# A change to a kernel

A Trainium2 kernel in Tile. Each change is traced through the code before it is run; then its result is given, and at the end why.

## The inputs

From the reference program:

~~~python
D_MODEL = 1024
BATCH = 1
SEQ = 256
DEPTH = 2
GRID_W = 64
CTX_LEN = 256
D_MIX = D_MODEL
N_MIXERS = 4
D_GROUP = D_MIX // N_MIXERS
D_FF = 2816
N_MOD = 9
EPS = 1e-6
POOL_WINDOWS = (2, 4, 8, 16)
POOL_CH = D_GROUP // len(POOL_WINDOWS)
HY_ORDER = 2
HY_SHORT = 3
HY_BANDS = 16
HY_EMB = 1 + 2 * HY_BANDS
HY_FFN = 64
HY_FILTER_CH = HY_ORDER * 2 * D_GROUP
HY_DECAY_MIN = -math.log(1e-2) / 1.5
HY_DECAY_MAX = -math.log(1e-2) / 0.3
GLA_HEADS = 4
GLA_DK = D_GROUP // 2 // GLA_HEADS
GLA_DV = D_GROUP // GLA_HEADS
GLA_QK = GLA_HEADS * GLA_DK
GLA_LOWRANK = 16
GLA_TAU = 16.0
GLA_CHUNK = 64
CONV_WIDTH = 31
COL_K = 0
COL_V = COL_K + GLA_QK
COL_GF = COL_V + D_GROUP
COL_GB = COL_GF + GLA_LOWRANK
COL_Q = COL_GB + GLA_LOWRANK
COL_R = COL_Q + GLA_QK
COL_POOL = COL_R + D_GROUP
COL_HY = COL_POOL + D_GROUP
COL_CONV = COL_HY + 3 * D_GROUP
P_IN = COL_CONV + 2 * D_GROUP
kernel_name = 'hybrid_prefix_diffusion_block'
~~~

The reference program's inputs, by name, type and shape:

~~~text
x: float32 [1, 256, 1024]
c: float32 [1, 1024]
ctx: float32 [1, 256, 1024]
c_ctx: float32 [1024]
ada_w: float32 [2, 1024, 9216]
ada_b: float32 [2, 9216]
ffn1_norm: float32 [2, 1024]
ffn1_wi: float32 [2, 1024, 5632]
ffn1_wo: float32 [2, 2816, 1024]
mix_norm: float32 [2, 1024]
w_in: float32 [2, 1024, 2336]
w_out: float32 [2, 1024, 1024]
pool_w: float32 [2, 4, 64, 64]
pool_scale: float32 [2, 256]
hy_short_w: float32 [2, 3, 768]
hy_short_b: float32 [2, 768]
hy_w1: float32 [2, 33, 64]
hy_b1: float32 [2, 64]
hy_w2: float32 [2, 64, 64]
hy_b2: float32 [2, 64]
hy_w3: float32 [2, 64, 1024]
hy_deltas: float32 [2, 1024]
hy_bias: float32 [2, 2, 256]
gla_gw_f: float32 [2, 16, 128]
gla_gb_f: float32 [2, 128]
gla_gw_b: float32 [2, 16, 128]
gla_gb_b: float32 [2, 128]
gla_norm: float32 [2, 64]
conv_dw_w: float32 [2, 31, 256]
conv_dw_b: float32 [2, 256]
conv_ln_g: float32 [2, 256]
conv_ln_b: float32 [2, 256]
ffn2_norm: float32 [2, 1024]
ffn2_wi: float32 [2, 1024, 5632]
ffn2_wo: float32 [2, 2816, 1024]
final_norm: float32 [1024]
~~~

## The kernel

This version passes the check below. Parts that the changes do not touch are left out, as marked.

~~~python
import math
from contextlib import ExitStack, contextmanager
import numpy as np
import concourse.bass as bass
import concourse.tile as tile
from concourse import mybir
F32 = mybir.dt.float32
F32R = mybir.dt.float32r
I32 = mybir.dt.int32
U8 = mybir.dt.uint8
AF = mybir.ActivationFunctionType
ALU = mybir.AluOpType
AX = mybir.AxisListType
P = 128
D = 1024
KT = D // P
S = 256
FF = 2816
FT = FF // P
EPS = 1e-6
NMOD = 9
P_IN = 2336
C_K, C_V, C_G, C_Q, C_R, C_POOL, C_HY, C_CONV = 0, 128, 384, 416, 544, 800, 1056, 1824
ORDER, NF, DG = 2, 256, 256
CW = 31
TAU = 16.0
QSCALE = 32.0 ** -0.5
MAGIC = 12582912.0
PRE, LATE = 400, 200
TWO_PI_HI = 6.28125
TWO_PI_LO = 2.0 * math.pi - 6.28125
VECS = [("ada_b", 72), ("ffn1_norm", 8), ("mix_norm", 8), ("ffn2_norm", 8), ("final_norm", 8), ("hy_short_w", 18),
        ("hy_short_b", 6), ("pool_scale", 2), ("conv_ln_g", 2), ("conv_ln_b", 2), ("conv_dw_b", 2), ("conv_dw_w", 62),
        ("gla_gb_f", 1), ("gla_gb_b", 1), ("gla_norm", 1)]
GROUPS = [(C_K, 128), (C_G, 160), (C_V, 256), (C_HY, 256), (C_HY + 256, 256), (C_HY + 512, 256),
          (C_CONV + 256, 256), (C_CONV, 256), (C_R, 256), (C_POOL, 256)]
class Builder:
    def __init__(self, ctx, tc, t, out):
        self.tc, self.nc, self.t, self.out = tc, tc.nc, t, out
        self.uid = 0
        pool = lambda name, bufs, **kw: ctx.enter_context(tc.tile_pool(name=name, bufs=bufs, **kw))
# ... lines 42 to 46 left out
        self.tp = pool("tmp", 6)
        self.rawp = pool("raw", 4)
        self.hip = pool("whi", 2)
        self.lop = pool("wlo", 2)
        self.bigp = pool("big", 2)
        self.accp = pool("acc", 2)
        self.psm = pool("psm", 4, space=bass.MemoryType.PSUM)
        self.psa = pool("psa", 4, space=bass.MemoryType.PSUM)
        self.drp = pool("dram", 1, space=bass.MemoryType.DRAM)
        self.consts()
    def nm(self, s):
        self.uid += 1
        return f"{s}_{self.uid}"
    def const(self, shape, dt=F32, name="c"):
        n = self.nm(name)
        return self.cp.tile(shape, dt, tag=n, name=n)
    def small(self, w, dt=F32, tag="sm16"):
        return self.sm.tile([P, w], dt, tag=tag, name=self.nm(tag))
    def h(self, shape=(P, 512), dt=F32, name="h"):
        return self.hp.tile(list(shape), dt, tag="h", name=self.nm(name))
    def tmp(self, shape=(P, 512), dt=F32, name="tmp"):
        return self.tp.tile(list(shape), dt, tag="tmp", name=self.nm(name))
    def big(self, shape, dt=F32, name="big"):
        return self.bigp.tile(list(shape), dt, tag="big", name=self.nm(name))
    def ps(self, shape=(P, 512)):
        return self.psm.tile(list(shape), F32, tag="psm", name=self.nm("psm"))
    def pa(self, shape=(P, 512)):
        return self.psa.tile(list(shape), F32, tag="psa", name=self.nm("psa"))
    @contextmanager
    def prio(self, delta):
        tc = self.tc
        base = tc.cur_priority
        tc.cur_priority = max(0, base + delta)
        start = tc.cur_priority
        yield
        tc.cur_priority = base + tc.cur_priority - start
    def consts(self):
        nc, t = self.nc, self.t
        self.ident = self.const([P, P], name="ident")
        nc.sync.dma_start(out=self.ident, in_=t["k_ident"])
        self.ones = self.const([P, P], name="ones")
        nc.gpsimd.memset(self.ones, 1.0)
        self.blk2 = self.const([P, 2], name="blk2")
        self.maskf = self.const([P, P], U8, name="maskf")
        self.maskb = self.const([P, P], U8, name="maskb")
        self.tneg = self.const([P, 2], name="tneg")
        self.cvec = self.const([P, KT, 2], name="cvec")
    def late_consts(self):
        nc, t = self.nc, self.t
        nc.gpsimd.dma_start(out=self.blk2, in_=t["k_blk2"])
        nc.gpsimd.dma_start(out=self.tneg, in_=t["k_tneg"])
        for src, dst in (("k_maskf", self.maskf), ("k_maskb", self.maskb)):
            m = self.tmp((P, P))
            nc.gpsimd.dma_start(out=m, in_=t[src])
            nc.vector.tensor_copy(dst, m)
    def split(self, hi, lo, src):
        self.nc.scalar.copy(hi, src)
        self.nc.vector.tensor_tensor(lo, src, hi.bitcast(F32), op=ALU.subtract)
    def mm3(self, ps, ah, al, bh, bl, first, last):
        mm = self.nc.tensor.matmul
        mm(ps, lhsT=ah, rhs=bh, start=first, stop=False)
        mm(ps, lhsT=ah, rhs=bl, start=False, stop=False)
        mm(ps, lhsT=al, rhs=bh, start=False, stop=last)
    def rsqrt(self, src, n, scale):
        nc = self.nc
        v = self.small(n)
        nc.vector.tensor_scalar(v, src, scale, EPS, op0=ALU.mult, op1=ALU.add)
        i1 = self.small(n, I32)
        nc.vector.tensor_single_scalar(i1, v.bitcast(I32), 1, op=ALU.logical_shift_right)
        i2 = self.small(n, I32)
        nc.vector.tensor_scalar(i2, i1, -1.0, float(0x5F3759DF), op0=ALU.mult, op1=ALU.add)
        y = i2.bitcast(F32)
        for _ in range(3):
            a = self.small(n)
            nc.vector.scalar_tensor_tensor(a, y, -0.5, y, op0=ALU.mult, op1=ALU.mult)
            b = self.small(n)
            nc.vector.tensor_tensor(b, a, v, op=ALU.mult)
            y2 = self.small(n)
            nc.vector.scalar_tensor_tensor(y2, b, 1.5, y, op0=ALU.add, op1=ALU.mult)
            y = y2
        return y
    def bcast(self, r, ntile):
        nc = self.nc
        ps = self.pa((P, ntile * P))
        dg = self.tmp((P, ntile, P), name="diag")
        for j in range(ntile):
            nc.vector.tensor_scalar(dg[:, j, :], self.ident, r[:, j:j + 1], None, op0=ALU.mult)
        for j in range(ntile):
            nc.tensor.matmul(ps[:, j * P:(j + 1) * P], lhsT=self.ones, rhs=dg[:, j, :], start=True, stop=True)
        return ps
    def vectors(self):
        nc = self.nc
        n = sum(c for _, c in VECS)
        vt = self.const([P, 2, n], name="vec")
        nc.sync.dma_start(out=vt, in_=self.t["vecs"].rearrange("l p n -> p l n"))
        self.vec = []
        for l in range(2):
            v, at = {}, 0
            for name, c in VECS:
                v[name] = vt[:, l, at:at + c]
                at += c
            self.vec.append(v)
    def ada_init(self):
        nc, t = self.nc, self.t
        craw = self.const([P, KT, 2], name="craw")
        nc.sync.dma_start(out=craw, in_=t["cvec"])
        nc.scalar.activation(self.cvec, craw, AF.Silu)
        self.c4 = self.const([P, KT, 4], F32R, name="c4")
        for v in range(2):
            self.split(self.c4[:, :, 2 * v], self.c4[:, :, 2 * v + 1], self.cvec[:, :, v])
        self.sum4 = self.const([4, 2], name="sum4")
        nc.gpsimd.dma_start(out=self.sum4, in_=t["k_sum4"])
        self.mods = [self.const([P, 2, 72], name="mods") for _ in range(2)]
        self.gs = {}
        self.gate = {}
    def ada_load(self, l, slab, half, pool, eng):
        w = pool.tile([P, 4, 512], F32, tag=pool is self.rawp and "raw" or "big", name=self.nm("adaw"))
        eng.dma_start(out=w, in_=self.t["ada_w"][l, slab][:, half * 4:half * 4 + 4])
        return w
    def ada_pe(self, l, slab, pool):
        nc = self.nc
        ps = self.pa((4, 512))
        for half in range(2):
            w = self.ada_load(l, slab, half, pool, nc.sync)
            wh, wl = self.whl((P, 4, 512))
            self.split(wh, wl, w)
            for k in range(4):
                c4 = self.c4[:, half * 4 + k, :]
                nc.tensor.matmul(ps, lhsT=c4, rhs=wh[:, k, :], start=half == 0 and k == 0, stop=False)
                nc.tensor.matmul(ps, lhsT=c4, rhs=wl[:, k, :], start=False, stop=half == 1 and k == 3)
        row = self.tmp((4, 512), name="row")
        nc.scalar.copy(row, ps)
        pt = self.pa((P, 4, 2))
        for j in range(4):
            nc.tensor.matmul(pt[:, j, :], lhsT=row[:, j * P:(j + 1) * P], rhs=self.sum4, start=True, stop=True)
        for v in range(2):
            nc.vector.tensor_tensor(self.mods[l][:, v, slab * 4:slab * 4 + 4], pt[:, :, v],
                                    self.vec[l]["ada_b"][:, slab * 4:slab * 4 + 4], op=ALU.add)
    def ada_group(self, l, chunks, vecs):
        nc = self.nc
        nv, nsl = len(vecs), 2 * len(chunks)
        red = self.redp(nv, nsl * 16)
        for i in range(nsl):
            slab = chunks[0] * 2 + i
            ws = []
            for half in range(2):
                ws.append(self.ada_load(l, slab, half, self.bigp, nc.sync))
            accs = [self.accp.tile([P, 512], F32, tag="acc", name=self.nm("acc")) for _ in vecs]
            for half in range(2):
                for vi, v in enumerate(vecs):
                    acc = accs[vi]
                    for k in range(4):
                        kk = half * 4 + k
                        sc = self.cvec[:, kk, v:v + 1]
                        if kk == 0:
                            nc.vector.tensor_scalar(acc, ws[half][:, k, :], sc, None, op0=ALU.mult)
                        else:
                            nc.vector.scalar_tensor_tensor(acc, ws[half][:, k, :], sc, acc, op0=ALU.mult, op1=ALU.add)
                    if half == 1:
                        tr = self.tmp(name="acct")
                        nc.vector.transpose(tr, acc)
                        nc.vector.tensor_reduce(red[:, vi, i * 16:i * 16 + 16], tr.rearrange("p (c q) -> p c q", q=32),
                                                axis=AX.X, op=ALU.add)
                    yield
        nt = nsl * 4
        ps = self.pa((P, nv, nt))
        sel = self.tmp((P, 4, P), name="sel")
        nc.gpsimd.dma_start(out=sel, in_=self.t["k_sel"].rearrange("p (q m) -> p q m", q=4))
        rv = red.rearrange("p v (n q) -> p q v n", q=4)
        for q in range(4):
            nc.tensor.matmul(ps, lhsT=sel[:, q, :], rhs=rv[:, q], start=q == 0, stop=q == 3)
        c0 = chunks[0] * 8
        for vi, v in enumerate(vecs):
            nc.vector.tensor_tensor(self.mods[l][:, v, c0:c0 + nt], ps[:, vi, :], self.vec[l]["ada_b"][:, c0:c0 + nt], op=ALU.add)
        self.derive(l, chunks, vecs)
        yield
    def redp(self, nv, n):
        nm = self.nm("red")
        return self.sm.tile([P, nv, n], F32, tag="red", name=nm, bufs=2)
    def derive(self, l, chunks, vecs):
        nc = self.nc
        names = {1: "ffn1", 4: "mix", 7: "ffn2"}
        for c in chunks:
            for v in vecs:
                m = self.mods[l][:, v, c * 8:c * 8 + 8]
                if c in names:
                    g = self.const([P, 8], name="gs")
                    nc.vector.scalar_tensor_tensor(g, m, 1.0, self.vec[l][names[c] + "_norm"], op0=ALU.add, op1=ALU.mult)
                    self.gs[l, names[c], v] = g
                elif c in (2, 8):
                    g = self.const([P, 8], name="gt")
                    nc.vector.tensor_scalar(g, m, 0.5, None, op0=ALU.mult)
                    self.gate[l, "ffn1" if c == 2 else "ffn2", v] = g
                elif c == 5:
                    self.gate[l, "mix", v] = m
    def shift(self, l, name, v):
        c = {"ffn1": 0, "mix": 3, "ffn2": 6}[name]
        return self.mods[l][:, v, c * 8:c * 8 + 8]
    def load_x(self):
        self.x = [self.xp.tile([P, 512], F32, tag="x", name=self.nm("x")) for _ in range(KT)]
        for m in range(KT):
            self.nc.sync.dma_start(out=self.x[m], in_=self.t["xt"][m])
            self.sumsq(m, 0, 512)
    def sumsq(self, m, lo, n):
        nc = self.nc
        sq = self.tmp((P, n), name="sq")
        nc.scalar.activation(sq, self.x[m][:, lo:lo + n], AF.Square)
        if m == 0:
            self.ss = [sq]
        elif m < KT - 1:
            nc.vector.tensor_tensor(self.ss[0], self.ss[0], sq, op=ALU.add)
        else:
            self.ss.append((lo, n, sq))
    def rstd(self, lo, n):
        nc = self.nc
        ps = self.pa((P, n // P))
        last, off = next((q, lo - a) for a, c, q in self.ss[1:] if a <= lo and lo + n <= a + c)
        for j in range(n // P):
            a = lo + j * P
            nc.tensor.matmul(ps[:, j:j + 1], lhsT=self.ss[0][:, a:a + P], rhs=self.ones[:, 0:1], start=True, stop=False)
            nc.tensor.matmul(ps[:, j:j + 1], lhsT=last[:, off + j * P:off + j * P + P], rhs=self.ones[:, 0:1], start=False, stop=True)
        return self.rsqrt(ps, n // P, 1.0 / D)
    def norm(self, l, name, T):
        nc = self.nc
        yh = [self.yp.tile([P, T], F32R, tag="y", name=self.nm("yh")) for _ in range(KT)]
        yl = [self.yp.tile([P, T], F32R, tag="y", name=self.nm("yl")) for _ in range(KT)]
        for v in range(T // S):
            rb = self.bcast(self.rstd(v * S, S), S // P)
            s = slice(v * S, v * S + S)
            for k in range(KT):
# ... lines 277 to 279 left out
                sh = self.shift(l, name, v)[:, k:k + 1]
                nc.scalar.activation(yh[k][:, s], a, AF.Identity, bias=sh)
                nc.vector.scalar_tensor_tensor(yl[k][:, s], a, sh, yh[k][:, s].bitcast(F32), op0=ALU.add, op1=ALU.subtract)
        return yh, yl
    def load(self, src):
        raw = self.rawp.tile(list(src.shape), F32, tag="raw", name=self.nm("raw"))
        self.nc.sync.dma_start(out=raw, in_=src)
        return raw
    def whl(self, shape):
        return (self.hip.tile(list(shape), F32R, tag="whi", name=self.nm("whi")),
                self.lop.tile(list(shape), F32R, tag="wlo", name=self.nm("wlo")))
    def project(self, m, wh, wl, act, gate, T, last):
        nc = self.nc
        n = len(act)
        parts = [(v * S, S) for v in range(T // S)] if last and m == KT - 1 else [(0, T)]
        for lo, w in parts:
            ps = self.ps((P, w))
            for i, (k, hi, lw) in enumerate(act):
                self.mm3(ps, wh[:, k], wl[:, k], hi[:, lo:lo + w], lw[:, lo:lo + w], i == 0, i == n - 1)
            for v in range(lo // S, (lo + w) // S):
                s = slice(v * S, v * S + S)
                nc.vector.scalar_tensor_tensor(self.x[m][:, s], ps[:, v * S - lo:v * S - lo + S], gate[v][:, m:m + 1],
                                               self.x[m][:, s], op0=ALU.mult, op1=ALU.add)
            if last:
                self.sumsq(m, lo, w)
    def ffn(self, l, name, T, fill):
        nc = self.nc
        wi, wo = self.t[name + "_wi"][l], self.t[name + "_wo"][l]
        yh, yl = self.norm(l, name, T)
        for half, (f0, f1) in enumerate(((0, 12), (12, 22))):
            hs = []
            for f in range(f0, f1):
                wh, wl = self.whl((P, 2 * KT, P))
                self.split(wh, wl, self.load(wi[f]))
                hh, hl = self.h((P, T), F32R, "hh"), self.h((P, T), F32R, "hl")
                for s in [slice(v * S, v * S + S) for v in range(T // S)] if f == 0 else [slice(0, T)]:
                    n = s.stop - s.start
                    pg, pv = self.ps((P, n)), self.ps((P, n))
                    for k in range(KT):
                        self.mm3(pg, wh[:, k, :], wl[:, k, :], yh[k][:, s], yl[k][:, s], k == 0, k == KT - 1)
                    for k in range(KT):
                        self.mm3(pv, wh[:, KT + k, :], wl[:, KT + k, :], yh[k][:, s], yl[k][:, s], k == 0, k == KT - 1)
                    sg = self.tmp((P, n), name="sg")
                    nc.scalar.activation(sg, pg, AF.Silu)
                    nc.vector.tensor_tensor(sg, pv, sg, op=ALU.mult)
                    self.split(hh[:, s], hl[:, s], sg)
                hs.append((f - f0, hh, hl))
                fill()
            n = f1 - f0
            gate = [self.gate[l, name, v] for v in range(T // S)]
            for m in range(KT):
                wh, wl = self.whl((P, n, P))
                self.split(wh, wl, self.load(wo[m][:, f0:f1]))
                self.project(m, wh, wl, hs, gate, T, half == 1)
                if half == 0 or m < KT - 2:
                    fill()
    def spectra(self, l):
        nc, t = self.nc, self.t
        z = self.tmp((33, NF), name="z")
        nc.gpsimd.dma_start(out=z, in_=t["k_z"])
        wt = self.tmp((64, 130), name="hw")
        nc.gpsimd.dma_start(out=wt, in_=t["hy_mlp"][l])
        cur, k = z, 33
        for j in range(2):
            ps = self.pa((64, NF))
            nc.tensor.matmul(ps, lhsT=wt[:k, 64 * j:64 * j + 64], rhs=cur[:k, :], start=True, stop=True)
            a = self.tmp((64, NF), name="arg")
            nc.vector.tensor_scalar(a, ps, wt[:, 128 + j:129 + j], None, op0=ALU.add)
            q = self.tmp((64, NF), name="quo")
            nc.vector.tensor_scalar(q, a, 1.0 / (2.0 * math.pi), MAGIC, op0=ALU.mult, op1=ALU.add)
            nc.vector.tensor_scalar(q, q, MAGIC, None, op0=ALU.subtract)
            nc.vector.scalar_tensor_tensor(a, q, -TWO_PI_HI, a, op0=ALU.mult, op1=ALU.add)
            nc.vector.scalar_tensor_tensor(a, q, -TWO_PI_LO, a, op0=ALU.mult, op1=ALU.add)
            nc.vector.tensor_scalar(a, a, -math.pi, math.pi, op0=ALU.max, op1=ALU.min)
            nxt = self.tmp((64, NF), name="sin")
            nc.scalar.activation(nxt, a, AF.Sin)
            cur, k = nxt, 64
        ht = []
        w3 = [self.h((64, 512), name="w3") for _ in range(2)]
        dl = [self.h((P, 512), name="dl") for _ in range(2)]
        for o in range(2):
            nc.gpsimd.dma_start(out=w3[o], in_=t["hy_w3"][l][:, o * 512:o * 512 + 512])
            nc.gpsimd.dma_start(out=dl[o], in_=t["hy_deltas"][l:l + 1, o * 512:o * 512 + 512].broadcast_to([P, 512]))
            nc.scalar.activation(dl[o], dl[o], AF.Abs)
        for tt in range(2):
            row = []
            for o in range(2):
                ps = self.pa()
                nc.tensor.matmul(ps, lhsT=cur[:, tt * P:(tt + 1) * P], rhs=w3[o], start=True, stop=True)
                dec = self.tmp(name="dec")
                nc.scalar.activation(dec, dl[o], AF.Exp, scale=self.tneg[:, tt:tt + 1])
                hh = self.h(name="filt")
                nc.vector.tensor_tensor(hh, ps, dec, op=ALU.mult)
                row.append(hh)
            ht.append(row)
        nps = self.pa((P, 2, 256))
        for o in range(2):
            i = 0
            for tt in range(2):
                ab = self.tmp(name="abs")
                nc.scalar.activation(ab, ht[tt][o], AF.Abs)
                for dr in range(2):
                    nc.tensor.matmul(nps[:, o, :], lhsT=self.ones, rhs=ab[:, dr * 256:dr * 256 + 256], start=i == 0, stop=i == 3)
                    i += 1
        rinv = self.tmp((P, 2, 256), name="rinv")
        nc.vector.tensor_scalar(rinv, nps, EPS, None, op0=ALU.add)
        nc.vector.reciprocal(rinv, rinv)
        bias = self.h((P, 512), name="hyb")
        nc.gpsimd.dma_start(out=bias, in_=t["hy_bias"][l].rearrange("a b -> (a b)").unsqueeze(0).broadcast_to([P, 512]))
        eo = [[self.h((P, 2, 256), name="eo") for _ in range(2)] for _ in range(2)]
        for tt in range(2):
            for o in range(2):
                f, b = ht[tt][o][:, 0:256], ht[tt][o][:, 256:512]
                if tt == 0:
                    nc.vector.memset(ht[tt][o][0:1, 256:512], 0.0)
                nc.vector.tensor_tensor(eo[0][tt][:, o, :], f, b, op=ALU.add)
                nc.vector.tensor_tensor(eo[1][tt][:, o, :], f, b, op=ALU.subtract)
        for i, name in enumerate(("k_cos", "k_sin")):
            m = self.h((P, 2, NF), name="dft")
            nc.gpsimd.dma_start(out=m, in_=t[name].rearrange("(a p) f -> p a f", p=P))
            for ft in range(2):
                ps = self.pa((P, 2, 256))
                for tt in range(2):
                    nc.tensor.matmul(ps, lhsT=m[:, tt, ft * P:(ft + 1) * P], rhs=eo[i][tt], start=tt == 0, stop=tt == 1)
                sp = self.tmp((P, 2, 256), name="sp")
                nc.vector.tensor_tensor(sp, ps, rinv, op=ALU.mult)
                if i == 0:
                    nc.vector.tensor_tensor(sp, sp, bias.rearrange("p (o c) -> p o c", o=2), op=ALU.add)
                nc.gpsimd.dma_start(out=self.spec[l][i, ft], in_=sp)
    def mix(self, l, last):
        nc, t = self.nc, self.t
        T = S if last else 2 * S
        nq = T // S
        w = t["w_in"][l]
        vec = self.vec[l]
        yh, yl = self.norm(l, "mix", 2 * S)
        self.mh, self.ml = {}, {}
        def fm(wg, c, n, TT, lo=0):
            wh, wl = wg
            ps = self.ps((P, TT - lo))
            for k in range(KT):
                self.mm3(ps[:n], wh[:, k, c:c + n], wl[:, k, c:c + n], yh[k][:, lo:TT], yl[k][:, lo:TT], k == 0, k == KT - 1)
            return ps
        def group(c0, n):
            at = KT * sum(c for _, c in GROUPS[:GROUPS.index((c0, n))])
            with self.prio(-PRE):
                wh, wl = self.whl((P, KT, n))
                self.split(wh, wl, self.load(w[:, at:at + KT * n].rearrange("p (k n) -> p k n", k=KT)))
            return wh, wl
        def tm(wg, tt):
            ps = self.ps((P, 256))
            s = slice(tt * P, tt * P + P)
            for k in range(KT):
                self.mm3(ps, yh[k][:, s], yl[k][:, s], wg[0][:, k, :], wg[1][:, k, :], k == 0, k == KT - 1)
            return ps
        wk, wgq = group(C_K, P), group(C_G, 32 + P)
        kk, gg, qq = self.h(name="k"), self.h((32, 512), name="g"), self.h((P, T), name="q")
        for v in range(2):
            s = slice(v * S, v * S + S)
            nc.scalar.copy(kk[:, s], fm(wk, 0, P, s.stop, s.start))
            nc.scalar.copy(gg[:, s], fm(wgq, 0, 32, s.stop, s.start)[:32])
        nc.scalar.copy(qq, fm(wgq, 32, P, T))
        wg = group(C_V, 256)
        vv = []
        for tt in range(4):
            if tt % 2 == 0:
                v2 = self.h((P, 2, 256), name="v")
            nc.scalar.copy(v2[:, tt % 2, :], tm(wg, tt))
            vv.append(v2[:, tt % 2, :])
        self.gla(l, kk, gg, qq, vv, nq)
        uc = []
        for g in range(3):
            wg = group(C_HY + g * 256, 256)
            for i in range(2):
# ... lines 454 to 457 left out
                sw = vec["hy_short_w"]
                with self.prio(-PRE):
                    nc.scalar.activation(u, pv, AF.Identity, scale=sw[:, 6 + ch:7 + ch], bias=vec["hy_short_b"][:, ch:ch + 1])
                    nc.vector.scalar_tensor_tensor(u[:, :, 1:S], pv[:, :, 0:S - 1], sw[:, ch:ch + 1], u[:, :, 1:S],
                                                   op0=ALU.mult, op1=ALU.add)
                    nc.vector.scalar_tensor_tensor(u[:, :, 0:S - 1], pv[:, :, 1:S], sw[:, 12 + ch:13 + ch], u[:, :, 0:S - 1],
                                                   op0=ALU.mult, op1=ALU.add)
                uc.append(u.rearrange("p s n -> p (s n)"))
        self.hyena(l, uc, nq)
        wg = group(C_CONV + 256, 256)
        wa = group(C_CONV, 256)
        glu = self.big((P, 2, 2, 288), name="glu")
        nc.gpsimd.memset(glu, 0.0)
        for i in range(2):
            pg = fm(wg, i * P, P, T)
            pv = fm(wa, i * P, P, T)
            th = self.tmp((P, T), name="th")
            with self.prio(-PRE):
                nc.scalar.activation(th, pg, AF.Tanh, scale=0.5)
                nc.vector.scalar_tensor_tensor(glu[:, i, :nq, 15:271], th.rearrange("p (s n) -> p s n", n=S), 1.0,
                                               pv.rearrange("p (s n) -> p s n", n=S), op0=ALU.add, op1=ALU.mult)
        wg = group(C_R, 256)
        for i in range(2):
            r = self.h((P, T), name="r")
            with self.prio(-PRE):
                nc.scalar.activation(r, fm(wg, i * P, P, T), AF.Silu)
            self.rr.append(r)
        self.gla_gate(l, nq)
        wg = group(C_POOL, 256)
        up = []
        for tt in range(T // P):
            ps = tm(wg, tt)
            u = self.h((P, 2, 2, P), name="up")
            with self.prio(-PRE):
                nc.gpsimd.memset(u, 0.0)
                pv = ps.rearrange("p (a b c) -> p a b c", a=2, b=2)
                for b in range(2):
                    nc.scalar.copy(u[:, :, b, 64 * b:64 * b + 64], pv[:, :, b, :])
            up.append(u)
        self.pool(l, up, nq)
        cacc = []
# ... lines 499 to 520 left out
    def mixed(self, k, src):
        T = src.shape[1]
        self.mh[k] = self.yp.tile([P, T], F32R, tag="y", name=self.nm("mh"))
        self.ml[k] = self.yp.tile([P, T], F32R, tag="y", name=self.nm("ml"))
        self.split(self.mh[k], self.ml[k], src)
    def conv_norm(self, l, cacc, nq):
        nc = self.nc
        T = nq * S
# ... lines 529 to 539 left out
        ps = self.pa((P, n))
# ... lines 541 to 548 left out
    def hyena(self, l, uc, nq):
        nc, t = self.nc, self.t
        T = nq * S
        def dftm(name):
            m = self.h((P, 2, NF), name="dft")
            nc.sync.dma_start(out=m, in_=t[name].rearrange("(a p) f -> p a f", p=P))
            return m
        fwd = [dftm("k_cos"), dftm("k_sin")]
        inv = [dftm("k_icos"), dftm("k_isin")]
        sp = [[None] * 2 for _ in range(2)]
# ... lines 559 to 562 left out
        def tok(pair):
            res = []
            for tt in range(2):
                ps = self.pa((P, nq, 2, P))
                for s in range(nq):
                    for c in range(2):
                        nc.tensor.transpose(ps[:, s, c, :], pair[c][:, s * S + tt * P:s * S + tt * P + P], self.ident)
                o = self.h((P, nq, 256), name="tok")
                nc.scalar.copy(o, ps.rearrange("p s c n -> p s (c n)"))
                res.append(o)
            return res
# ... lines 574 to 621 left out
    def pool(self, l, up, nq):
        nc, t = self.nc, self.t
        T = nq * S
# ... lines 625 to 643 left out
    def gla(self, l, kk, gg, qq, vv, nq):
        nc, t = self.nc, self.t
        vec = self.vec[l]
        NC = 8
# ... lines 648 to 699 left out
        before = [dict(), dict()]
        fin = [None, None]
        for seq in (1, 0):
            for d in range(2):
                s = fin[d]
                chunks = range(4) if d == 0 else range(3, -1, -1)
                for ci, c in enumerate(chunks):
                    gc = seq * 4 + c
                    before[d][gc] = s
                    if seq == 0 and ci == 3:
                        break
                    tt, off = gc // 2, 64 * (gc % 2)
                    up = self.pa((P, 256))
                    nc.tensor.matmul(up, lhsT=kdt[d][off:off + 64, tt * P:(tt + 1) * P], rhs=vv[tt][off:off + 64, :],
                                     start=True, stop=True)
                    ns = self.stp(name="st")
                    if s is None:
                        nc.vector.tensor_copy(ns, up)
                    else:
                        nc.vector.scalar_tensor_tensor(ns, s, dec[d][:, gc:gc + 1], up, op0=ALU.mult, op1=ALU.add)
                    s = ns
                fin[d] = s
            if seq == 1 and nq == 1:
                continue
            self.gla_read(seq, ke, qbd, vv, before)
        self.rr = []
    def gla_gate(self, l, nq):
# ... lines 727 to 729 left out
        T = nq * S
        n = T // P
        ss = self.pa((P, 2, n, 2))
        for pair in range(2):
            sq = self.tmp((P, T), name="osq")
            nc.scalar.activation(sq, self.ot[pair][:, :T], AF.Square)
            for j in range(n):
                nc.tensor.matmul(ss[:, pair, j, :], lhsT=sq[:, j * P:(j + 1) * P], rhs=self.blk2, start=True, stop=True)
        r = self.rsqrt(ss.rearrange("p a j h -> p (a j h)"), 4 * n, 1.0 / 64.0)
        for pair in range(2):
            rx = self.tmp((P, 2 * n, 64), name="rx")
            nc.vector.tensor_copy(rx, r[:, pair * 2 * n:(pair + 1) * 2 * n].unsqueeze(2).broadcast_to([P, 2 * n, 64]))
            rxf = rx.rearrange("p a b -> p (a b)")
            rb = self.pa((P, T))
            for j in range(n):
                nc.tensor.matmul(rb[:, j * P:(j + 1) * P], lhsT=rxf[:, j * P:(j + 1) * P], rhs=self.ident, start=True, stop=True)
            o = self.ot[pair][:, :T]
            nc.vector.scalar_tensor_tensor(o, o, vec["gla_norm"], rb, op0=ALU.mult, op1=ALU.mult)
            nc.vector.tensor_tensor(o, o, rr[pair], op=ALU.mult)
            self.mixed(4 + pair, o)
    def stp(self, name):
        return self.sm.tile([P, 256], F32, tag="st", name=self.nm(name), bufs=8)
    def gla_read(self, seq, ke, qbd, vv, before):
        nc = self.nc
        if seq == self.nq - 1:
            self.ot = [self.h((P, self.nq * S), name="ot") for _ in range(2)]
        po = [self.pa((P, 2, S)) for _ in range(2)]
        for cp in range(2):
            tt = seq * 2 + cp
            tok = slice(tt * P, tt * P + P)
            am = []
            for d in range(2):
                pm = self.pa((P, 4, P))
                nc.tensor.matmul(pm, lhsT=ke[d][:, tok], rhs=qbd[d][:, :, tok], start=True, stop=True)
                am.append(self.tmp((P, 4, P), name="am"))
                nc.gpsimd.memset(am[d], 0.0)
                nc.vector.copy_predicated(am[d], (self.maskf, self.maskb)[d].unsqueeze(1).broadcast_to([P, 4, P]), pm)
            a = am[0]
            nc.vector.tensor_tensor(a, am[0], am[1], op=ALU.add)
            for pair in range(2):
                hs = slice(2 * pair, 2 * pair + 2)
                hc = slice(pair * P, pair * P + P)
                terms = [(po[pair][:, :, cp * P:cp * P + P], vv[tt][:, hc], a[:, hs, :])]
                for c in (2 * cp, 2 * cp + 1):
                    gc = seq * 4 + c
                    for d in range(2):
                        if before[d][gc] is not None:
                            terms.append((po[pair][:, :, c * 64:c * 64 + 64], before[d][gc][:, hc],
                                          qbd[d][:, hs, gc * 64:gc * 64 + 64]))
                for i, (dst, lh, rh) in enumerate(terms):
                    nc.tensor.matmul(dst, lhsT=lh, rhs=rh, start=i == 0, stop=i == len(terms) - 1)
        for pair in range(2):
            for h2 in range(2):
                nc.scalar.copy(self.ot[pair][64 * h2:64 * h2 + 64, seq * S:(seq + 1) * S], po[pair][64 * h2:64 * h2 + 64, h2, :])
    def finish(self):
        nc = self.nc
        rb = self.bcast(self.rstd(0, S), 2)
        for k in range(KT):
            o = self.h((P, S), name="fin")
            nc.vector.scalar_tensor_tensor(o, self.x[k][:, :S], self.vec[1]["final_norm"][:, k:k + 1], rb, op0=ALU.mult, op1=ALU.mult)
            nc.sync.dma_start(out=self.out[k], in_=o)
    def run(self):
        self.spec = [self.drp.tile([2, 2, P, 512], F32, tag=f"spec{l}", name=f"spec{l}") for l in range(2)]
        self.vectors()
        self.ada_init()
        self.load_x()
        for slab, pool in ((0, self.rawp), (2, self.rawp), (1, self.bigp), (3, self.rawp)):
            self.ada_pe(0, slab, pool)
        self.derive(0, [0, 1], [0, 1])
        self.late_consts()
        with self.prio(LATE):
            self.spectra(0)
        def filler(per, *groups):
            def units():
                for g in groups:
                    yield from self.ada_group(*g)
            g = units()
            acc = [0.0]
            def fill(n=None):
                acc[0] += per if n is None else n
                while acc[0] >= 1.0:
                    acc[0] -= 1.0
                    with self.prio(LATE):
                        if next(g, "end") == "end":
                            acc[0] = -1e9
            return fill
        two = [0, 1]
        fill = filler(1.2, (0, [2], two), (0, [3, 4, 5], two))
        self.ffn(0, "ffn1", 512, fill)
        fill(1e6)
        self.mix(0, False)
        for slab in range(12, 18):
            self.ada_pe(0, slab, self.rawp)
        self.derive(0, [6, 7, 8], two)
        self.spectra(1)
        fill = filler(1.4, (1, [0, 1, 2], two), (1, [3, 4], two))
        self.ffn(0, "ffn2", 512, fill)
        fill(1e6)
        fill = filler(0.6, (1, [5, 6, 7, 8], [0]))
        self.ffn(1, "ffn1", 512, fill)
        fill(1e6)
        self.mix(1, True)
        self.ffn(1, "ffn2", S, lambda: None)
        self.finish()
def _constants():
    f = np.float32
    k = {}
    k["k_ident"] = np.eye(P, dtype=f)
    sel = np.zeros((P, 4, P), f)
    for q in range(4):
        for pb in range(4):
            for c in range(32):
                sel[pb * 32 + c, q, q * 32 + c] = 1
    k["k_sel"] = sel.reshape(P, 4 * P)
    k["k_sum4"] = np.array([[1, 0], [1, 0], [0, 1], [0, 1]], f)
    blk = np.zeros((P, 2), f)
    blk[:64, 0] = 1
    blk[64:, 1] = 1
    k["k_blk2"] = blk
    j, c = np.arange(P)[:, None], np.arange(P)[None, :]
    same = j // 64 == c // 64
    k["k_maskf"] = ((j <= c) & same).astype(f)
    k["k_maskb"] = ((j >= c) & same).astype(f)
    n = S
    tl = np.linspace(0.0, 1.0, n, dtype=f)
    k["k_tneg"] = np.ascontiguousarray((-tl).reshape(2, P).T)
    wpos = (f(2.0 * math.pi / n) * np.arange(n, dtype=f)).astype(f)
    bands = np.linspace(1e-4, 15, 16, dtype=f)
    ang = (bands[None, :] * wpos[:, None]).astype(f).astype(np.float64)
    k["k_z"] = np.ascontiguousarray(np.concatenate([tl[:, None], np.cos(ang).astype(f), (-np.sin(ang)).astype(f)], 1).T)
    th = 2.0 * math.pi * np.outer(np.arange(n), np.arange(NF) + 0.5) / 512.0
    k["k_cos"] = np.cos(th).astype(f)
    k["k_sin"] = np.sin(th).astype(f)
    k["k_icos"] = np.ascontiguousarray((np.cos(th) / 256.0).astype(f).T)
    k["k_isin"] = np.ascontiguousarray((np.sin(th) / 256.0).astype(f).T)
    def box(m, w):
        pos = np.arange(m)
        lo, hi = np.clip(pos - w // 2, 0, m), np.clip(pos - w // 2 + w, 0, m)
        b = np.zeros((m, m))
        for i in range(m):
            b[i, lo[i]:hi[i]] = 1.0 / (hi[i] - lo[i])
        return b
    pm = np.zeros((2, 4, n, n))
    for i, w in enumerate((2, 4, 8, 16)):
        pm[0, i] = (np.kron(box(4, w), box(64, w)) - np.eye(n)).T
        pm[1, i] = (box(n, w) - np.eye(n)).T
    k["k_pool"] = pm.astype(f)
    return k
def _layout(x, c, ctx, c_ctx, **w):
    con = np.ascontiguousarray
    L = 2
# ... lines 881 to 883 left out
    a["ada_w"] = con(w["ada_w"].reshape(L, KT, P, 18, 512).transpose(0, 3, 2, 1, 4))
    for f in ("ffn1", "ffn2"):
        a[f + "_wi"] = con(w[f + "_wi"].reshape(L, KT, P, 2, FT, P)[:, :, :, ::-1].transpose(0, 4, 2, 3, 1, 5)
                           .reshape(L, FT, P, 2 * KT, P))
# ... lines 888 to 892 left out
    for name, n in VECS:
# ... lines 894 to 896 left out
        elif name == "gla_norm":
            v = np.concatenate([v, v], -1)
        cols.append(v.reshape(L, n, P).transpose(0, 2, 1))
    a["vecs"] = con(np.concatenate(cols, -1))
    mlp = np.zeros((L, 64, 130), np.float32)
# ... lines 902 to 904 left out
    mlp[:, :, 129] = w["hy_b2"]
    a["hy_mlp"] = mlp
    for name in ("hy_w3", "hy_deltas", "hy_bias"):
        a[name] = con(w[name])
    pw = np.zeros((L, 2, P, P), np.float32)
# ... lines 910 to 915 left out
    a["pool_w"], a["gla_gw"] = pw, gw
    return a
def build(tc, t, out):
    with ExitStack() as ctx:
        Builder(ctx, tc, t, out).run()
def kernel(**inputs):
    import concourse.bacc as bacc
    from concourse.bass_utils import run_bass_kernel_spmd
    nc = bacc.Bacc("TRN2", target_bir_lowering=False, num_devices=1)
# ... lines 925 to 927 left out
    for name, a in host.items():
        arrays[f"in_{name}_dram"] = a
        t[name] = nc.dram_tensor(f"in_{name}_dram", a.shape, mybir.dt.from_np(a.dtype), kind="ExternalInput").ap()
    out = nc.dram_tensor("out_0_dram", (KT, P, S), F32, kind="ExternalOutput").ap()
# ... lines 932 to 936 left out
~~~

## The check

Each version is built for the chip and then run in the instruction-level simulator with its race detector on. The run must end, and the outputs must be finite and agree with the reference within bounds. A version can fail by a data race, a semaphore race, a deadlock, NaN or inf, wrong values, a read of memory that it has not written, or a refusal by the build. The simulator fills memory that was never written with NaN and refuses most reads of bytes that still belong to an earlier tile. Tile gives a tile its slot at its first write; tiles of one tag take their slots in the order in which the code first writes them, while other ready work may be reordered; a deadlock over slots is found when the kernel is built. The race detector takes semaphore waits and drains, with what follows from them, as order. Queue order serves between TensorE's matmuls and transposes, except in the row-tile case below; on another engine it does not order a compute instruction's write after an earlier compute instruction's read, whatever the distance. It also counts as data races, when nothing orders them, two engines on one PSUM bank and 32-partition quadrant, reads included; two matmuls from different row tiles of one tiling mode into one bank and quadrant; and two Pool instructions in which different Q7 cores both read or both write the same 16 partitions, the cores being counted from each operand's start partition. A wait on an engine's compute instruction covers its earlier compute instructions. Most reads of SBUF or PSUM bytes last written under another tensor's name are refused, padding included.

## Change 1, to the kernel above

~~~diff
--- before.py
+++ after.py
@@ -80,6 +80,20 @@
         start = tc.cur_priority
         yield
         tc.cur_priority = base + tc.cur_priority - start
+    def mark(self):
+        found = {}
+        for i in reversed(self.nc.cur_bb.bb.instructions):
+            if i.engine in (mybir.EngineType.DVE, mybir.EngineType.SP) and i.engine not in found:
+                found[i.engine] = i
+                if len(found) == 2:
+                    break
+        return found
+    @contextmanager
+    def after(self, mark):
+        with ExitStack() as es:
+            for i in mark.values():
+                es.enter_context(self.tc.issue_after(i))
+            yield
     def consts(self):
         nc, t = self.nc, self.t
         self.ident = self.const([P, P], name="ident")
@@ -94,7 +108,6 @@
     def late_consts(self):
         nc, t = self.nc, self.t
         nc.gpsimd.dma_start(out=self.blk2, in_=t["k_blk2"])
-        nc.gpsimd.dma_start(out=self.tneg, in_=t["k_tneg"])
         for src, dst in (("k_maskf", self.maskf), ("k_maskb", self.maskb)):
             m = self.tmp((P, P))
             nc.gpsimd.dma_start(out=m, in_=t[src])
@@ -324,21 +337,30 @@
                     nc.vector.tensor_tensor(sg, pv, sg, op=ALU.mult)
                     self.split(hh[:, s], hl[:, s], sg)
                 hs.append((f - f0, hh, hl))
-                fill()
+                fill(1.0)
             n = f1 - f0
             gate = [self.gate[l, name, v] for v in range(T // S)]
             for m in range(KT):
                 wh, wl = self.whl((P, n, P))
                 self.split(wh, wl, self.load(wo[m][:, f0:f1]))
                 self.project(m, wh, wl, hs, gate, T, half == 1)
-                if half == 0 or m < KT - 2:
-                    fill()
+                if half == 0 or m < KT - 3:
+                    fill(0.5)
     def spectra(self, l):
         nc, t = self.nc, self.t
-        z = self.tmp((33, NF), name="z")
-        nc.gpsimd.dma_start(out=z, in_=t["k_z"])
-        wt = self.tmp((64, 130), name="hw")
-        nc.gpsimd.dma_start(out=wt, in_=t["hy_mlp"][l])
+        z, wt = self.tmp((33, NF), name="z"), self.tmp((64, 130), name="hw")
+        bias = self.tmp((1, 512), name="hyb")
+        row = [self.h((1, 512), name="dl") for _ in range(2)]
+        w3 = [self.h((64, 512), name="w3") for _ in range(2)]
+        nc.sync.dma_start(out=z, in_=t["k_z"])
+        nc.sync.dma_start(out=wt, in_=t["hy_mlp"][l])
+        for o in range(2):
+            nc.sync.dma_start(out=row[o], in_=t["hy_deltas"][l:l + 1, o * 512:o * 512 + 512])
+            nc.sync.dma_start(out=w3[o], in_=t["hy_w3"][l][:, o * 512:o * 512 + 512])
+        nc.sync.dma_start(out=bias, in_=t["hy_bias"][l:l + 1].rearrange("l a b -> l (a b)"))
+        dft = [self.h((P, 2, NF), name="dft") for _ in range(2)]
+        for i, name in enumerate(("k_cos", "k_sin")):
+            nc.sync.dma_start(out=dft[i], in_=t[name].rearrange("(a p) f -> p a f", p=P))
         cur, k = z, 33
         for j in range(2):
             ps = self.pa((64, NF))
@@ -355,14 +377,12 @@
             nc.scalar.activation(nxt, a, AF.Sin)
             cur, k = nxt, 64
         ht = []
-        w3 = [self.h((64, 512), name="w3") for _ in range(2)]
-        dl = [self.h((P, 512), name="dl") for _ in range(2)]
+        dl = [self.pa() for _ in range(2)]
         for o in range(2):
-            nc.gpsimd.dma_start(out=w3[o], in_=t["hy_w3"][l][:, o * 512:o * 512 + 512])
-            nc.gpsimd.dma_start(out=dl[o], in_=t["hy_deltas"][l:l + 1, o * 512:o * 512 + 512].broadcast_to([P, 512]))
-            nc.scalar.activation(dl[o], dl[o], AF.Abs)
+            nc.scalar.activation(row[o], row[o], AF.Abs)
+            nc.tensor.matmul(dl[o], lhsT=self.ones[0:1, :], rhs=row[o], start=True, stop=True)
         for tt in range(2):
-            row = []
+            hrow = []
             for o in range(2):
                 ps = self.pa()
                 nc.tensor.matmul(ps, lhsT=cur[:, tt * P:(tt + 1) * P], rhs=w3[o], start=True, stop=True)
@@ -370,8 +390,8 @@
                 nc.scalar.activation(dec, dl[o], AF.Exp, scale=self.tneg[:, tt:tt + 1])
                 hh = self.h(name="filt")
                 nc.vector.tensor_tensor(hh, ps, dec, op=ALU.mult)
-                row.append(hh)
-            ht.append(row)
+                hrow.append(hh)
+            ht.append(hrow)
         nps = self.pa((P, 2, 256))
         for o in range(2):
             i = 0
@@ -384,27 +404,23 @@
         rinv = self.tmp((P, 2, 256), name="rinv")
         nc.vector.tensor_scalar(rinv, nps, EPS, None, op0=ALU.add)
         nc.vector.reciprocal(rinv, rinv)
-        bias = self.h((P, 512), name="hyb")
-        nc.gpsimd.dma_start(out=bias, in_=t["hy_bias"][l].rearrange("a b -> (a b)").unsqueeze(0).broadcast_to([P, 512]))
         eo = [[self.h((P, 2, 256), name="eo") for _ in range(2)] for _ in range(2)]
         for tt in range(2):
             for o in range(2):
-                f, b = ht[tt][o][:, 0:256], ht[tt][o][:, 256:512]
+                hv = ht[tt][o].rearrange("p (d n) -> p d n", d=2)
+                nc.vector.tensor_tensor(hv, hv, rinv[:, o:o + 1, :].broadcast_to([P, 2, 256]), op=ALU.mult)
                 if tt == 0:
-                    nc.vector.memset(ht[tt][o][0:1, 256:512], 0.0)
-                nc.vector.tensor_tensor(eo[0][tt][:, o, :], f, b, op=ALU.add)
-                nc.vector.tensor_tensor(eo[1][tt][:, o, :], f, b, op=ALU.subtract)
-        for i, name in enumerate(("k_cos", "k_sin")):
-            m = self.h((P, 2, NF), name="dft")
-            nc.gpsimd.dma_start(out=m, in_=t[name].rearrange("(a p) f -> p a f", p=P))
+                    nc.vector.memset(hv[0:1, 1, :], 0.0)
+                nc.vector.tensor_tensor(eo[0][tt][:, o, :], hv[:, 0, :], hv[:, 1, :], op=ALU.add)
+                nc.vector.tensor_tensor(eo[1][tt][:, o, :], hv[:, 0, :], hv[:, 1, :], op=ALU.subtract)
+        nc.vector.tensor_tensor(eo[0][0][0:1], eo[0][0][0:1], bias.rearrange("p (o n) -> p o n", o=2), op=ALU.add)
+        for i, m in enumerate(dft):
             for ft in range(2):
                 ps = self.pa((P, 2, 256))
                 for tt in range(2):
                     nc.tensor.matmul(ps, lhsT=m[:, tt, ft * P:(ft + 1) * P], rhs=eo[i][tt], start=tt == 0, stop=tt == 1)
                 sp = self.tmp((P, 2, 256), name="sp")
-                nc.vector.tensor_tensor(sp, ps, rinv, op=ALU.mult)
-                if i == 0:
-                    nc.vector.tensor_tensor(sp, sp, bias.rearrange("p (o c) -> p o c", o=2), op=ALU.add)
+                nc.scalar.copy(sp, ps)
                 nc.gpsimd.dma_start(out=self.spec[l][i, ft], in_=sp)
     def mix(self, l, last):
         nc, t = self.nc, self.t
@@ -793,43 +809,42 @@
         self.vectors()
         self.ada_init()
         self.load_x()
+        nc = self.nc
+        nc.sync.dma_start(out=self.tneg, in_=self.t["k_tneg"])
+        self.spectra(0)
         for slab, pool in ((0, self.rawp), (2, self.rawp), (1, self.bigp), (3, self.rawp)):
             self.ada_pe(0, slab, pool)
         self.derive(0, [0, 1], [0, 1])
-        self.late_consts()
-        with self.prio(LATE):
-            self.spectra(0)
         def filler(per, *groups):
             def units():
                 for g in groups:
                     yield from self.ada_group(*g)
             g = units()
             acc = [0.0]
-            def fill(n=None):
-                acc[0] += per if n is None else n
+            def fill(w):
+                acc[0] += per * w
+                m = self.mark()
                 while acc[0] >= 1.0:
                     acc[0] -= 1.0
-                    with self.prio(LATE):
+                    with self.after(m):
                         if next(g, "end") == "end":
                             acc[0] = -1e9
             return fill
         two = [0, 1]
-        fill = filler(1.2, (0, [2], two), (0, [3, 4, 5], two))
+        fill = filler(1.0, (0, [2], two), (0, [3, 4, 5], two), (0, [6, 7], two))
         self.ffn(0, "ffn1", 512, fill)
         fill(1e6)
+        self.late_consts()
         self.mix(0, False)
-        for slab in range(12, 18):
-            self.ada_pe(0, slab, self.rawp)
-        self.derive(0, [6, 7, 8], two)
         self.spectra(1)
-        fill = filler(1.4, (1, [0, 1, 2], two), (1, [3, 4], two))
+        fill = filler(1.0, (0, [8], two), (1, [0, 1, 2], two), (1, [3, 4], two))
         self.ffn(0, "ffn2", 512, fill)
         fill(1e6)
-        fill = filler(0.6, (1, [5, 6, 7, 8], [0]))
+        fill = filler(0.5, (1, [5, 6, 7, 8], [0]))
         self.ffn(1, "ffn1", 512, fill)
         fill(1e6)
         self.mix(1, True)
-        self.ffn(1, "ffn2", S, lambda: None)
+        self.ffn(1, "ffn2", S, lambda w: None)
         self.finish()
 def _constants():
     f = np.float32
~~~

### Trace

1. The diff, hunk by hunk.
 - `mark` and `after` are new: they find the last DVE and SP instructions and open `issue_after` on each.
 - `late_consts` loses the `tneg` DMA.
 - `ffn` calls `fill(1.0)` and `fill(0.5)`, with the bound at `m < KT - 3`.
 - `spectra` takes `z`, `wt`, `bias` (tag `tmp`) and `row`, `w3`, `dft` (tag `h`) at the top, all loaded by SP DMAs.
 - `dl` becomes two `psa` tiles, written by a K=1 matmul. The inner list is renamed `hrow`.
 - `rinv` now scales the filters, `bias` is added to row 0 of `eo[0][0]`, and `sp` is a ScalarE copy.
 - `run`: `tneg` and `spectra(0)` move before `ada_pe`. The fillers change, `late_consts` moves before `mix(0)`, and the `ada_pe` loop over slabs 12 to 17 goes.

2. Filler counts. Is each gate set before `gate = [self.gate[l, name, v] ...]`? Group `(0, [2], two)` has 2 slabs of 2 yields, and `derive` runs in the 5th `next`. The first half of `ffn` makes 12 calls at 1.0 each, so 12 units run. Group `(0, [8], two)` likewise leads the filler of `ffn2`. Chunks 6 and 7 are finished by `fill(1e6)` before `mix(0, False)`. For layer 1, chunks 0 to 4 are done before its `ffn1`, and 5 to 8 before `mix(1, True)`. On exhaustion `acc[0] = -1e9` ends the loop. No missing key.

3. Moved constants. `tneg` is written by the SP DMA in `run` before `spectra(0)` reads it. `blk2` and the masks are read in `gla_gate` and `gla_read`, both inside `mix`, and `late_consts` precedes that. Every first reader follows its writer under the same name.

4. Arithmetic of `spectra`. Each partition of `nps` holds the same sum per (o, channel), so scaling both halves of `hv` by `rinv[:, o:o + 1, :]` equals scaling the result after the DFT. The bias goes to time index 0 only, where `np.cos(th)` is 1 for every frequency, so each real frequency gains exactly `bias`. The sine part gets none, as before. The memset on `hv[0:1, 1, :]` covers old columns 256:512 of partition 0. The values agree.

5. PSUM. `dl[o]` is [128, 512] fp32, one full bank, written by TensorE and read by ScalarE `Exp`. `ps` sits in another bank and is read by VectorE. Live `psa` tiles are `dl[0]`, `dl[1]`, `nps` and rotating `ps`, within 4 slots. The Trainium skill's PSUM page counts collisions per bank and quadrant, and no bank here has two unordered engines. The K=1 operands `self.ones[0:1, :]` and `row[o]` both start at partition 0 in SBUF.

6. Tag `h`. Live at most in `spectra`: row 2, w3 2, dft 2, filt 4, eo 4, giving 14. The pool line is left out, but the first half of `ffn` holds 24 `h` tiles at once in `hs`. The tag suffices.

7. Tag `tmp`, `self.tp = pool("tmp", 6)`, in `spectra(0)`. Which tiles are alive from outside? `load_x` calls `sumsq(m, 0, 512)`, which keeps `self.ss = [sq]` and one appended `sq` until `rstd` in the first `norm`. That is 2. Then `z`, `wt`, `bias` make 5, and `arg` makes 6. The matmul of j=0 has freed `z`, so `quo` takes its slot: ss 2, wt, bias, arg, quo = 6. `quo` is dead before `sin`, so `sin` fits. For j=1 the live set before `arg` is ss 2, wt, bias, sin0 = 5. `arg` makes 6, sin0 is freed by the matmul, and `quo` fits. The peak is exactly 6, so this call gets through.

8. The same tag in `spectra(1)`, called right after `self.mix(0, False)`. How many `ss` tiles are alive there? The next `norm(0, "ffn2", 512)` calls `self.rstd` for both sequences and reads `self.ss`, which must describe x after the mix update. The only printed route from an x update to `sumsq` is `project` with `last`, and there `parts = [(v * S, S) for v in range(T // S)] if last and m == KT - 1`. With T = 512 the last m makes two parts, each appending its own `sq`. So `ss` is one accumulated tile plus two appended: 3 slots. The call of `project` in `mix` lies in the omitted lines, so this rests on the printed helper and on what `rstd` needs.

9. Count with 3 held.
 - Before the change: ss 3, z, wt = 5; arg = 6; z is freed by the matmul; quo = 6; quo is freed and sin fits. For j=1: ss 3, wt, sin0 = 5, and again at most 6. That agrees with the passing version.
 - After the change: the DMAs first-write z, wt and bias, giving ss 3 + 3 = 6. The matmul of j=0 frees `z`, and `arg` takes the slot: ss 3, wt, bias, arg = 6. Next, `nc.vector.tensor_scalar(q, a, 1.0 / (2.0 * math.pi), MAGIC, ...)` is the first write of `quo` and needs a 7th slot.

10. Can any of the six be released without `quo`?
 - `arg` is read by the reductions with `q` and then by `Sin`, so it waits on `quo`.
 - `wt` is read by the j=1 matmul, whose `cur` is `sin` of j=0, so it waits on `quo`.
 - `bias` is last read by the add into `eo[0][0][0:1]`, which descends from the filters, so it waits on `quo`.
 - The three `ss` tiles are read by the `rstd` matmuls of the next `norm`. Those write a `self.pa` tile that comes after all `psa` tiles of `spectra(1)` in code order. Tiles of one tag are first written in code order, and the `ps` of j=1 needs `sin`. They wait on `quo` too.
 Could `bias` take its slot after `quo`? Its DMA stands before the loop, and first writes within `tmp` keep code order, so no. The cycle is closed on any schedule.

11. Remaining places. `late_consts` runs with 3 `ss` tiles and one `m` at a time, which fits. The `ada_group` units add `acct` or `sel` to at most 3, which fits. `issue_after` edges point to earlier instructions and make no cycle of their own. Whether `nc.cur_bb.bb.instructions` can be walked this way is not shown, and no verdict rests on it. `spectra` has no third call.

12. Weighing. Arithmetic, gates, banks and constants hold. The decisive fact is `bias` moved from tag `h` into the 6-slot `tmp` tag and held across the sine loop, while `mix(0)` leaves three sum-of-squares tiles alive. `spectra(0)` fits at exactly 6 and `spectra(1)` needs 7. The forecast is a slot deadlock found when the kernel is built. The remaining doubt is the unseen `project` call in `mix`: a single 512-wide last part would leave room.

Verdict before the run: it deadlocks (chance of passing: 10 in 100).

### Result

The version deadlocked.

~~~text
DeadlockException: Deadlock detected!
Tile adaw_1041_5665 (needed by I-5666, InstDMACopy from kernel.py::177) is waiting for a slot of tag 'big' of pool 'big' (bufs=2); all of that tag's slots are held by adaw_1003_5385, adaw_1004_5387.
Tile whi_1015_5462 (needed by I-5466, InstTensorCopy from kernel.py::116) is waiting for a slot of tag 'whi' of pool 'whi' (bufs=2); all of that tag's slots are held by whi_1007_5395, whi_991_5266.
Tile quo_891_5003 (needed by I-5004, InstTensorScalarPtr from kernel.py::371) is waiting for a slot of tag 'tmp' of pool 'tmp' (bufs=6); all of that tag's slots are held by arg_890_5001, hw_881_4982, hyb_882_4983, sq_854_4725, sq_877_4951, sq_879_4979.
Tile raw_1055_5744 (needed by I-5745, InstDMACopy from kernel.py::299) is waiting for a slot of tag 'raw' of pool 'raw' (bufs=4); all of that tag's slots are held by raw_1017_5464, raw_1026_5534, raw_1035_5604, raw_1047_5677.
If the tiles on a line above must be live at the same time, raise bufs= for their tag or give some of them another tag.
  line 947, in kernel: with tile.TileContext(nc) as tc:
~~~

## Trying a fix

Steps 8 to 10 found it: the message's holders `arg_890`, `hw_881`, `hyb_882` and three `sq` tiles fill `tmp` (bufs=6), so `quo_891` waits forever. `hyb` alone needs another home; tag `h`, its place before the change, keeps the early SP load.

~~~diff
--- before.py
+++ after.py
@@ -350,5 +350,5 @@
         nc, t = self.nc, self.t
         z, wt = self.tmp((33, NF), name="z"), self.tmp((64, 130), name="hw")
-        bias = self.tmp((1, 512), name="hyb")
+        bias = self.h((1, 512), name="hyb")
         row = [self.h((1, 512), name="dl") for _ in range(2)]
         w3 = [self.h((64, 512), name="w3") for _ in range(2)]
~~~

With three `sq` tiles held, `spectra(1)` now peaks at `sq` 3, `hw`, `arg`, `quo`: exactly six. Tag `h` rises to at most 15 tiles here, while the first half of `ffn` holds 24, and its slots already fit 512 floats. The waits on `big`, `whi` and `raw` likely follow from the first. What remains is a race or a value fault that the failed build hid; the arithmetic recounts clean. Chance of passing: 83 in 100.

The patched version passed the check.

The pass confirms that moving `bias` alone to tag `h` cures the fault, with the rest of the change kept, including the early SP load; the patched version was not run on a chip. The patch writes no explicit order. The size of tag `h` and what `mix` may still hold in it stand in left-out lines, so the pass, and not the count, shows that `h` has room. The patch gives up one `h` slot, held by `hyb` from its load until the add into `eo[0][0][0:1]`. `spectra(1)` still peaks at six of six `tmp` slots, so one more tile held across the sine loop there would bring the deadlock back.

## Why change 1 failed

The rule that decides the case is this: a tile gets its slot at its first write, in code order within its tag, and keeps it until its last use. Loading a tile early therefore takes a slot early. Before the change `hyb` was an `h` tile, and tiles of different tags share no slots, so it never competed with `quo`.

On a chip. The build stops while the instructions are being ordered, so no program exists and nothing reaches a chip.

The trace in hindsight. The forecast of the trace was right. Steps 8 to 10 decided it, and the run with the patch bears them out.

Step 2 miscounts the fill units: `yield` stands inside `for vi, v in enumerate(vecs)`, so with two vectors a slab has 4 yields, `(0, [2], two)` has 8 before `derive`, and `derive` runs in the 9th `next`. The 12 calls still suffice.

Step 7 says "`arg` makes 6", but `arg` reads the `ps` of the matmul that ends `z`, so two `sq`, `wt`, `bias` and `arg` are 5 and `quo` is 6. Its count for j=1 repeats the slip: sin0 has ended before `arg` is written, and the write of `arg` is the last read of `wt`, so `quo` is only the 5th. Step 9, for the old code, says "arg = 6" where three `sq`, `wt` and `arg` are 5. The peaks of 6 in both steps stand.

Step 6's 14 holds as a bound but is not reached: `row` and `w3` have had their last reads before `eo` is written, so `dft`, the filters and `eo` make at most 10. In the patched version `hyb` makes at most 11.

Step 8 rested on the left-out `project` call in `mix`; the three `sq` tiles in the message settle it. Step 11 counts one `m` at a time in `late_consts`, but nothing holds the second load until the first copy is done; both `m` tiles with three `sq` make 5, which still fits. The step left open the walk over `nc.cur_bb.bb.instructions`; the patched version passes with it in place.

To carry over. When loads are hoisted to the top of a helper or change tag, count the tag's live tiles at each call of the helper, including tiles the caller still holds. A call that fits after `load_x` can be one slot short after a phase that leaves one more tile alive.
